# A change to a kernel

A Trainium2 kernel in raw Bass. Each change is traced through the code before it is run; then its result is given, and at the end why.

## The inputs

From the reference program:

~~~python
D_MODEL = 1024
BATCH = 1
SEQ = 1024
DEPTH = 1
CTX_LEN = 256
GRID_W = 64
D_MIX = D_MODEL
GLA_WIDTH = D_MIX // 2
CONV_WIDTH = D_MIX // 4
POOL_WIDTH = D_MIX - GLA_WIDTH - CONV_WIDTH
GLA_HEADS = 4
GLA_DV = GLA_WIDTH // GLA_HEADS
GLA_DK = GLA_DV // 2
GLA_KEY_WIDTH = GLA_HEADS * GLA_DK
GATE_RANK = 16
GATE_TAU = 16.0
CHUNK = 64
CONV_K = 3
CONV_HEADS = 4
POOL_WINDOWS = (2, 4, 8, 16)
POOL_GROUP = POOL_WIDTH // len(POOL_WINDOWS)
D_FF = 4 * D_MODEL
N_MOD = 6
EPS = 1e-6
Q_OFF = 0
K_OFF = Q_OFF + GLA_KEY_WIDTH
V_OFF = K_OFF + GLA_KEY_WIDTH
G_OFF = V_OFF + GLA_WIDTH
R_OFF = G_OFF + 2 * GATE_RANK
CB_OFF = R_OFF + GLA_WIDTH
CC_OFF = CB_OFF + CONV_WIDTH
CH_OFF = CC_OFF + CONV_WIDTH
P_OFF = CH_OFF + CONV_WIDTH
IN_COLS = P_OFF + POOL_WIDTH
kernel_name = 'hybrid_gla_conv_pool_dit_trunk'
_drawn_inputs = setup_inputs
def setup_inputs(seed: int = 0) -> dict:
    key = jax.random.key(seed)
    ks = jax.random.split(key, 20)
    f32 = jnp.float32
    nrm = lambda k, shape, s: jax.random.normal(k, shape, f32) * s
    return {
        'x': nrm(ks[0], (BATCH, SEQ, D_MODEL), 1.0),
        'c': nrm(ks[1], (BATCH, D_MODEL), 1.0),
        'ctx': nrm(ks[2], (BATCH, CTX_LEN, D_MODEL), 1.0),
        'c_ctx': nrm(ks[3], (D_MODEL,), 1.0),
        'w_mod': nrm(ks[4], (DEPTH, D_MODEL, N_MOD * D_MODEL), 0.5 * D_MODEL ** -0.5),
        'b_mod': nrm(ks[5], (DEPTH, N_MOD * D_MODEL), 0.02),
        'norm1_w': 1.0 + nrm(ks[6], (DEPTH, D_MODEL), 0.02),
        'norm2_w': 1.0 + nrm(ks[7], (DEPTH, D_MODEL), 0.02),
        'w_in': nrm(ks[8], (DEPTH, D_MODEL, IN_COLS), D_MODEL ** -0.5),
        'gla_gate_w': nrm(ks[9], (DEPTH, 2, GATE_RANK, GLA_KEY_WIDTH), GATE_RANK ** -0.5),
        'gla_gate_b': jax.random.uniform(ks[10], (DEPTH, 2, GLA_KEY_WIDTH), f32, 1.0, 5.0),
        'gla_norm_w': 1.0 + nrm(ks[11], (DEPTH, GLA_DV), 0.02),
        'conv_w': nrm(ks[12], (DEPTH, CONV_K, CONV_WIDTH), CONV_K ** -0.5),
        'pool_w': nrm(ks[13], (DEPTH, len(POOL_WINDOWS), POOL_GROUP, POOL_GROUP), POOL_GROUP ** -0.5),
        'pool_scale': 1.0 + nrm(ks[14], (DEPTH, POOL_WIDTH), 0.02),
        'w_out': nrm(ks[15], (DEPTH, D_MIX, D_MODEL), D_MIX ** -0.5),
        'w_mlp1': nrm(ks[16], (DEPTH, D_MODEL, D_FF), D_MODEL ** -0.5),
        'w_mlp2': nrm(ks[17], (DEPTH, D_FF, D_MODEL), D_FF ** -0.5),
        'final_norm_w': 1.0 + nrm(ks[18], (D_MODEL,), 0.02),
    }
def setup_inputs(seed=0):
    import zlib
    import numpy as np
    out = dict(_drawn_inputs(seed))
    spreads = {}
    factors = {'norm1_w': 6.302,
     'norm2_w': 41.263,
     'gla_gate_w': 2.749,
     'gla_norm_w': 64.0,
     'pool_scale': 64.0,
     'final_norm_w': 8.427,
     'ctx': 5.58,
     'c_ctx': 8.0,
     'gla_gate_b': 3.481}
    for name, (base, spread) in spreads.items():
        noise = np.random.default_rng([zlib.crc32(name.encode()), seed]).standard_normal(out[name].shape)
        drawn = base * np.exp(spread * noise) if base else spread * noise
        out[name] = __import__('jax').numpy.asarray(drawn.astype(out[name].dtype))
    for name, factor in factors.items():
        out[name] = (out[name] * factor).astype(out[name].dtype)
    return out
~~~

## The kernel

This version passes the check below. Parts that the changes do not touch are left out, as marked.

~~~python
from contextlib import ExitStack
import concourse.bass as bass
from concourse import mybir
F32 = mybir.dt.float32
F32R = mybir.dt.float32r
U8 = mybir.dt.uint8
U32 = mybir.dt.uint32
ALU = mybir.AluOpType
ACT = mybir.ActivationFunctionType
P = 128
D = 1024
KT = D // P
# ... lines 13 to 15 left out
HALF = 512
HEADS, DK, DV = 4, 64, 128
CH = 64
NCH = N // CH
TT = N // P
# ... lines 21 to 35 left out
M_OF = {name: m for m, name in enumerate(MAIN)}
# ... lines 37 to 44 left out
NPART = 7
ACC_A, ACC_C, ACC_B = range(3)
PARTS = ((ACC_A, 0, 0, True), (ACC_C, 1, 1, True), (ACC_A, 0, 1, False), (ACC_C, 0, 1, False),
         (ACC_A, 1, 1, False), (ACC_B, 0, 0, True), (ACC_A, 1, 0, False))
ADDS_TO = {2: 0, 3: 1, 4: 2, 6: 4}
READ_BEFORE = {3: 2, 4: 1, 5: 0}
NPROD = 2 * NPART
NMP = 16
# ... lines 53 to 60 stand in the diff
def put(tile, slot, *job):
    PLAN.setdefault((tile, slot), []).append(job)
def put_all(first, step, *jobs):
    for n, job in enumerate(jobs):
        put((first + step * n) // KT, (first + step * n) % KT, *job)
for _h in range(HEADS):
    for _i, _s in enumerate((2, 5, 7)):
# ... lines 68 to 134 left out
def hybrid_trunk(nc, wstream, wg_in, wm1, wm2, xt, ct, small_in, gw_in, out):
    ctx = ExitStack()
    with ctx:
# ... lines 138 to 184 left out
        a_sum = at("a_sum", [P, 4, P], F32, VCT1)
        ZB = area(16 * KIB)
        ZC = area(16 * KIB)
# ... lines 188 to 190 left out
        ZT = area(16 * KIB)
        ZF = cursor[0]
# ... lines 193 to 204 left out
        qe = at("qe", [P, HEADS, N], F32, ZB)
        vtok = at("vtok", [P, TT, HEADS * DV], F32, ZC)
# ... lines 207 to 214 left out
        tst = at("tst", [P, 2, NCH, DV], F32, ZT)
# ... lines 216 to 228 left out
        rso = at("rso", [P, N], F32, ZF + 14 * KIB)
# ... lines 230 to 237 left out
        ZG = ZA + 64 * KIB
# ... lines 239 to 245 left out
        held = at("held", [P, KP, P], F32, ZG + 8 * KIB)
# ... lines 247 to 275 left out
        ob = ctx.enter_context(nc.psum_tensor("ob", [P, N], F32))
        sm = ctx.enter_context(nc.psum_tensor("sm", [P, 2, HALF], F32))
        def sem(name):
            return ctx.enter_context(nc.semaphore(name))
# ... lines 280 to 331 left out
        y_normed = sem("y_normed")
# ... lines 333 to 358 left out
        w1_loaded = [sem("w1_loaded0"), sem("w1_loaded1")]
        w1_sum = sem("w1_sum")
        w1_hi = sem("w1_hi")
        w1_lo = sem("w1_lo")
# ... lines 363 to 372 left out
        hid_prod = sem("hid_prod")
# ... lines 374 to 378 left out
        t_sum = sem("t_sum")
        t_hi = sem("t_hi")
        t_lo = sem("t_lo")
# ... lines 382 to 413 left out
        def chunks_of(n):
            return range(8 * (n // 2) + n % 2, 8 * (n // 2) + 8, 2)
        def xg_count(k, half):
# ... lines 417 to 422 stand in the diff
            if k < 4:
                return y_gla(k), by_tile
            return (yconv[:, k - 4, :] if k < 6 else ypool[:, k - 6, :]), (lambda ap: ap)
# ... lines 426 to 435 left out
        def plain_banks(pair, b):
            return ob[:, :] if (pair, b) == (1, 0) else main[:, 1, :] if pair == 1 else main[:, 1 - b, :]
        def quarter1(b, i, l):
            return raw1[b][:, i, l * KP:(l + 1) * KP, :]
# ... lines 440 to 462 left out
        def stream1(pair):
            return T_MLP + 16 * (pair // 4) + 2 * (pair % 4)
        block = ctx.enter_context(nc.Block())
        @block.sync
        def _(sp):
# ... lines 468 to 523 left out
            def load_w1(pair, b, stream):
                for row in range(2):
                    sp.dma_start(raw1[b][:, row, :, :].rearrange("p k c -> p (k c)"),
                                 wstream[bass.ds(stream + row, 1)].rearrange("a p c -> p (a c)")).then_inc(w1_loaded[b], 16)
# ... lines 528 to 530 left out
            def keep_hidden(pair, j):
                sp.wait_ge(t_lo, pair * NPART + (T_AT[j] + 1))
                sp.dma_start(hidden_kept[bass.ds(pair, 1), j].rearrange("a p c -> p (a c)"),
                             stage[j][:, :, :].rearrange("p x n -> p (x n)").bitcast(F32)).then_inc(t_stored[j], 16)
# ... lines 535 to 547 left out
            sp.dma_start(raw1[1][:, 0, :, :].rearrange("p k c -> p (k c)"), wstream[stream1(1)]).then_inc(w1_loaded[1], 16)
            keep_x(2, 6, 8)
            sp.wait_ge(split_done, T_MLP + 2)
            sp.dma_start(raw1[1][:, 1, :, :].rearrange("p k c -> p (k c)"), wstream[stream1(1) + 1]).then_inc(w1_loaded[1], 16)
            sp.wait_ge(sum_made, 1 + 3 * KP)
# ... lines 553 to 573 stand in the diff
            for n in range(3):
                sp.wait_ge(x_stored[n], 16)
            sp.wait_ge(hid_prod, done + HID_AT[0] + 1)
            for m in range(4):
                load_x(m)
            sp.wait_ge(hid_prod, done + HID_AT[5] + 1)
            for m in range(4, KT):
                load_x(m)
            sp.wait_ge(w1_lo, (NMP - 2) * NPART)
            load_w2(1, last_half + 4, 1)
            for j in range(NPART):
                sp.wait_ge(t_stored[j], 16 * (NMP - 2))
            freed = {0: HID_AT[4], 2: HID_AT[3], 4: HID_AT[6]}
            for j in range(NPART):
# ... lines 588 to 590 left out
                if j in freed:
                    sp.wait_ge(hid_prod, done + freed[j] + 1)
                if j == 6:
                    sp.wait_ge(t_lo, NMP * NPART)
# ... lines 595 to 620 left out
        def _(pool):
# ... lines 622 to 625 left out
            pool.memset(gmask[:, 0:N + 1:CH], 0).then_inc(masks_made, 1)
# ... lines 627 to 629 left out
            pool.tensor_tensor(lo, wg[:, :, :], hi.bitcast(F32), ALU.subtract).then_inc(wg_split, 1)
            def split(b, n, linked):
# ... lines 632 to 634 left out
                pool.tensor_tensor(w_lo[:, b, :, :], raw[:, b, :, :], w_hi[:, b, :, :].bitcast(F32),
                                   ALU.subtract).then_inc(split_done, 1)
            def backward_states(h):
# ... lines 638 to 641 left out
                for q in range(NCH - 1):
                    c = NCH - 1 - q
                    if q >= 1:
                        pool.wait_ge(states_backward, (NCH - 1) * h + q)
                    pool.tensor_tensor(scaled_state[DK:P, :], tst[DK:P, h % 2, c, :], decay[DK:P, h, c:c + 1].broadcast_to([DK, DV]),
                                       ALU.mult).then_inc(states_scaled, 1)
                    pool.wait_ge(states_scaled, (NCH - 1) * h + q + 1)
                    pool.tensor_tensor(tst[DK:P, h % 2, c - 1, :], tst[DK:P, h % 2, c - 1, :], scaled_state[DK:P, :],
                                       ALU.add).then_inc(states_backward, 1)
            for t in range(NPROJ):
                if t == BACK_AT[0]:
                    backward_states(0)
                    pool.wait_ge(states_backward, NCH - 1)
# ... lines 655 to 660 left out
                if t >= 2 and PROJ[t - 2] in ("P0", "P1"):
# ... lines 662 to 667 left out
                    pool.tensor_tensor(y, y, upad[:, :, 9:9 + SEG], ALU.subtract).then_inc(pooled, 1)
# ... lines 669 to 675 left out
                for h in range(1, HEADS):
                    if t == BACK_AT[h]:
                        backward_states(h)
                        pool.wait_ge(states_backward, (NCH - 1) * (h + 1))
# ... lines 680 to 684 left out
            def split_pairs(first, last):
                with pool.Fori(first, last) as i:
                    for b in range(2):
                        pool.wait_ge(raw_loaded[b], i * 16 + 16)
# ... lines 689 to 712 stand in the diff
                    pool.wait_ge(w1_lo, (NMP - 3) * NPART + HID_AT[3] + 1)
                else:
                    pool.wait_ge(w2_lo, v * NPART + (4 - NPART))
                a11, a12, a21, a22 = quarter(s, 0, 0), quarter(s, 0, 1), quarter(s, 1, 0), quarter(s, 1, 1)
                sums = part_sum[:, :, :, :]
                pool.tensor_tensor(sums, a21, a22, ALU.add).then_inc(w2_sum, 1)
                pool.tensor_tensor(a21, a11, a21, ALU.subtract).then_inc(w2_sum, 1)
                pool.wait_ge(w2_sum, v * 4 + 1)
                pool.wait_ge(w2_lo, v * NPART + 1)
                pool.tensor_tensor(a11, sums, a11, ALU.subtract).then_inc(w2_sum, 1)
                pool.wait_ge(w2_sum, v * 4 + 3)
                pool.wait_ge(w2_lo, v * NPART + 2)
                pool.tensor_tensor(sums, a12, a11, ALU.subtract).then_inc(w2_sum, 1)
            part_sums(0, 0, first=True)
            part_sums(1, 1)
            with pool.Fori(1, NCK) as q:
# ... lines 729 to 731 left out
            for m in range(1, 4):
# ... lines 733 to 735 left out
                pool.tensor_tensor(sqx_sum, sqx[:, 0, :] if m == 1 else sqx_sum, sqx[:, m, :], ALU.add).then_inc(sqx_summed, 1)
# ... lines 737 to 742 left out
        def _(pe):
# ... lines 744 to 880 left out
            def scores(h, i, d):
# ... lines 882 to 885 left out
                for q in range(4):
                    for r in range(2):
                        t = slice((8 * i + 2 * q + r) * CH, (8 * i + 2 * q + r + 1) * CH)
                        keys = slice(r * CH, (r + 1) * CH)
                        for e, b in enumerate(banks):
                            rows = slice(e * DK, (e + 1) * DK)
                            ins = pe.matmul(sm[keys, b, q * P + r * CH:q * P + (r + 1) * CH], ku[rows, h, t], qe[rows, h, t],
# ... lines 893 to 895 left out
            def outputs(h, i):
                pe.wait_ge(states_decayed, 2 * h + i + 1)
                pe.wait_ge(a_ready, 2 * h + i + 1)
                if i == 0:
                    if h == 0:
                        pe.wait_ge(*ctx_freed(M_OF["K1"]))
                        pe.wait_ge(*ctx_freed(M_OF["K0"]))
                    else:
# ... lines 904 to 914 stand in the diff
                pe.wait_ge(sqo_made, h + 1)
                pe.matmul(sm[:, b, :], ones, sqo[:, i * HALF:(i + 1) * HALF], start=True, stop=True).then_inc(small_done, 1)
            def pool_product(i, half):
# ... lines 918 to 1079 left out
            def hidden_products(i, odd, nth=3):
                for n, j in enumerate(HID_ORDER):
                    acc = PARTS[j][0]
                    pe.wait_ge(w1_lo, i * NPART + (n + 1 - 2 * NPART))
# ... lines 1084 to 1101 left out
                    for kp in range(KP):
                        for m, (w, x) in enumerate(((0, 0), (0, 1), (1, 0))):
                            ins = pe.matmul(hid_bank(acc, odd), slots1[j][:, w, kp, :], parts[x][:, kp, :],
                                            start=PARTS[j][3] and kp == 0 and m == 0, stop=kp == KP - 1 and m == 2,
                                            skip_group_check=True)
                    ins.then_inc(hid_prod, 1)
# ... lines 1108 to 1114 left out
            def second_products(s, c, odd, first, between=None):
                v7, v14 = c * (2 * NPART) + s * NPART, c * (2 * NPROD) + s * NPROD
                for j, (acc, _, _, begins) in enumerate(PARTS):
                    pe.wait_ge(w2_lo, v7 + (j + 1))
                    if first and s == 0:
                        if j == 0:
                            pe.wait_ge(plain_relu, 4)
                        if j == 5:
                            pe.wait_ge(hid_relu, 3 * (NMP - 2))
                    elif first and j == 0:
                        pe.wait_ge(y_added, 3 * (NMP - 2))
# ... lines 1126 to 1129 left out
                    elif s == 1 and j == 0:
                        pe.wait_ge(x_added, c * (2 * NPROD))
                    if s == 1 and j == 1:
# ... lines 1133 to 1139 stand in the diff
                        if j in ADDS_TO:
                            pe.wait_ge(x_added, v14 + (2 * ADDS_TO[j] + q + 1))
                        for kp in range(2):
                            for n, (w, x) in enumerate(((0, 0), (0, 1), (1, 0))):
                                ins = pe.matmul(product_bank(s, acc, q), slots2[j][:, w, q, kp, :], tset[odd][j][kp][:, x, :],
                                                start=begins and kp == 0 and n == 0, stop=kp == 1 and n == 2,
                                                skip_group_check=True)
# ... lines 1147 to 1152 left out
            def last_sums(n, half):
                cols = slice(half * HALF, (half + 1) * HALF)
# ... lines 1155 to 1168 left out
        def _(act):
# ... lines 1170 to 1453 left out
            def plain_high(q):
                act.wait_ge(w1_loaded[1], 32)
# ... lines 1456 to 1461 left out
                act.activation(slots1[PLAIN[q]][:, 0, :, :], quarter1(1, q // 2, q % 2), ACT.Copy).then_inc(plain_hi, 1)
# ... lines 1463 to 1466 left out
            def w1_high(pair, n, b, first=False):
                j, v = HID_ORDER[n], pair - 2
                if j in (0, 5, 6):
                    act.wait_ge(w1_loaded[b], pair * 16 + 16 * b)
                else:
                    act.wait_ge(w1_sum, v * 4 + {1: 1, 4: 2, 2: 3, 3: 4}[j])
                if not first:
                    act.wait_ge(hid_prod, v * NPART + (n + 1 - NPART))
                elif j in (0, 5):
                    act.wait_ge(hid_done, 3)
                elif j == 2:
                    act.wait_ge(plain_read, 1)
                elif j == 1:
                    act.wait_ge(hid_done, 4)
                else:
                    act.wait_ge(sum_made, 13)
                act.activation(slots1[j][:, 0, :, :], operand1(b, j), ACT.Copy).then_inc(w1_hi, 1)
            def w2_high(u, s, j, first=False):
                if first:
                    act.wait_ge(hid_prod, (NMP - 3) * NPART + HID_AT[j] + 1)
# ... lines 1487 to 1507 left out
            def last_block(pair, odd):
                act.wait_ge(hid_prod, pair * NPART - NPART)
                relu_squared(odd, 1, 0, pair * 3 - 3, hid_bank(ACC_A, odd))
            def t_high(pair, odd, j, kind=""):
                if j in (1, 2, 4, 6):
                    act.wait_ge(t_sum, pair * 4 + {1: 1, 2: 2, 4: 3, 6: 4}[j])
                elif kind in ("first", "plain"):
                    act.wait_ge(plain_sq, 2 if kind == "first" else 4)
                else:
                    act.wait_ge(hid_sq, pair * 3 + {0: -5, 3: -4, 5: -3}[j])
                if kind == "first":
                    if j in (4, 6):
                        act.wait_ge(sum_made, 13)
# ... lines 1521 to 1527 stand in the diff
            def copy_out(i, odd, n, acc, at, row, half):
                act.wait_ge(hid_prod, i * NPART + (at + 1 - 2 * NPART))
                act.activation(hid_block(odd, row, half), hid_bank(acc, odd), ACT.Copy).then_inc(y_copied, 1)
            def first_out(i, odd):
                act.wait_ge(y_added, i * 3 - 5)
                relu_squared(odd, 0, 0, i * 3 - 5)
            def next_out(i, odd):
                act.wait_ge(y_added, i * 3 - 4)
                relu_squared(odd, 1, 1, i * 3 - 4)
            act.wait_ge(lo_made, LO_HID)
            plain_high(2)
            plain_high(3)
            plain_hidden(0, 0)
# ... lines 1541 to 1597 stand in the diff
                if last:
                    w2_high(0, 0, 0, True)
                    w2_high(0, 0, 1, True)
                else:
                    w1_high(i + 1, 0, new)
                next_out(i, odd)
                if not last:
                    w1_high(i + 1, 1, new)
                for j in T_ORDER[:2]:
                    t_high(i, odd, j, "last" if last else "")
# ... lines 1608 to 1615 stand in the diff
            period(NMP - 1, 1, "last")
            last_block(NMP - 1, 1)
            t_high(NMP - 1, 1, 2, "last")
            w2_high(0, 0, 3, True)
            t_high(NMP - 1, 1, 5, "last")
            w2_high(0, 0, 4, True)
            t_high(NMP - 1, 1, 4, "last")
            w2_high(0, 0, 5, True)
            t_high(NMP - 1, 1, 6, "last")
# ... lines 1625 to 1632 left out
            with act.Fori(1, NCK - 1) as c:
# ... lines 1634 to 1661 left out
        def _(dve):
# ... lines 1663 to 1673 left out
            tt(fold[:, :], fold[:, :], ident[:, 96:98], ALU.add).then_inc(c_ready, 1)
# ... lines 1675 to 1714 left out
            def weight_low(t):
                dve.wait_ge(hi_made, t + 1)
                tt(w_lo[:, t % 2, :, :], raw[:, t % 2, :, :], w_hi[:, t % 2, :, :].bitcast(F32),
                   ALU.subtract).then_inc(split_done, 1)
            dve.wait_ge(rs1_made, 3)
            for k in range(2):
                scale_part(k, slice(HALF, NA)).then_inc(x_scaled, 1)
            dve.wait_ge(rs1_made, 5)
            for k in range(2):
                scale_part(k, slice(0, HALF)).then_inc(x_scaled, 1)
# ... lines 1725 to 1728 left out
            ts(sq1[:, 0, N:NA], xs[:, 0, N:NA], ab1[:, 0, 3:4], ab1[:, 0, 1:2], ALU.mult, ALU.add).then_inc(x_scaled, 1)
# ... lines 1730 to 1746 left out
            tt(gw_parts[64:96, :, :], gw[64:96, :, :], gw_hi[64:96, :, :].bitcast(F32), ALU.subtract).then_inc(gw_split, 1)
# ... lines 1748 to 1753 left out
            tt(zsb[32:64, 0:N], main[0:32, 0, :], zsb[0:32, 0:N].bitcast(F32), ALU.subtract).then_inc(main_free[0], 1)
            tt(zsb[32:64, N:NA], ob[0:32, 0:NC], zsb[0:32, N:NA].bitcast(F32), ALU.subtract).then_inc(ctx_free[0], 1)
            def chain_states(h, part):
# ... lines 1757 to 1760 left out
                for q in range(steps * part, steps * (part + 1)):
                    if q >= 1:
                        dve.wait_ge(states_forward, (NCH - 1) * h + q)
                    stt(out=tst[0:DK, h % 2, q + 1, :], in0=tst[0:DK, h % 2, q, :], scalar=decay[0:DK, h, q:q + 1],
                        in1=tst[0:DK, h % 2, q + 1, :], op0=ALU.mult, op1=ALU.add).then_inc(states_forward, 1)
            def scores(h, i, d):
# ... lines 1767 to 1773 left out
                if d == 1:
                    if 2 * h + i >= 1:
                        dve.wait_ge(o_done, 2 * h + i)
                    tt(a_sum[:, :, :], a_f[:, :, :], a_b[:, :, :], ALU.add).then_inc(a_ready, 1)
                    dve.wait_ge(a_ready, 2 * h + i + 1)
# ... lines 1779 to 1785 stand in the diff
                dve.wait_ge(small_done, s + 1)
                a = COLS["bmod"][0] + (2 + MODS_EARLY[g]) * KT
                tt(mods[:, MODS_EARLY[g], :], sm[:, s % 2, 0:KT], small[:, a:a + KT], ALU.add).then_inc(small_free[s % 2], 1)
                dve.wait_ge(*small_freed(s))
                if MODS_EARLY[g] == 2:
                    link(stt(out=gain2[:, :], in0=mods[:, 2, :], scalar=1.0, in1=col("n2"), op0=ALU.add, op1=ALU.mult))
            jobs = {"ch": chain_states, "A": scores, "ns": head_sums, "md": mod_product}
            def gates(j):
                m = M_OF[f"g{j}"]
                dve.wait_ge(tile_done, m + 1)
                ts(t1[:, 0:N], main[:, m % 2, :], one_col("gb", j), 0.0, ALU.add, ALU.min)
                ts(t1[:, N:NA], ob[:, (m % 2) * HALF:(m % 2) * HALF + NC], one_col("gb", j), 0.0, ALU.add,
# ... lines 1798 to 1802 left out
                link(tt(t1[:, :], t1[:, :], t2[:, :], ALU.subtract))
# ... lines 1804 to 1812 left out
                tt(kuc[b, j, :], t2[b, N:NA], t1[b, N:NA], ALU.subtract).then_inc(gate_dif, 1)
# ... lines 1814 to 1924 left out
            def residual(m0, g, acc_made, sq_made, nth, before, between):
                dve.memset(acc2[:, :], 0.0).then_inc(acc_made, 1)
                dve.wait_ge(acc_made, 1)
                def add(i, b):
# ... lines 1929 to 1968 left out
            def low(half, n):
# ... lines 1970 to 1973 left out
                stt(out=h_lo[half][:, k, :], in0=xg[:, half, k, :], scalar=mods[:, 1, k:k + 1],
                    in1=h_hi[half][:, k, :].bitcast(F32), op0=ALU.add, op1=ALU.subtract).then_inc(lo_made, 1)
            def late_modulation(g):
                dve.wait_ge(late_turned, g + 1)
                a = COLS["bmod"][0] + (2 + MODS_LATE[g]) * KT
                tt(mods[:, MODS_LATE[g], :], ob[:, g * HALF:g * HALF + KT], small[:, a:a + KT], ALU.add).then_inc(mods_late, 1)
# ... lines 1980 to 1993 left out
            def plain_low(q):
                w = slots1[PLAIN[q]]
                dve.wait_ge(plain_hi, q + 1)
                tt(w[:, 1, :, :], quarter1(1, q // 2, q % 2), w[:, 0, :, :].bitcast(F32), ALU.subtract).then_inc(plain_lo, 1)
# ... lines 1998 to 2006 left out
            for n, k in enumerate(H_ORDER):
# ... lines 2008 to 2013 left out
            def w1_low(pair, n, b):
                j, v = HID_ORDER[n], pair - 2
                dve.wait_ge(w1_hi, v * NPART + (n + 1))
                tt(slots1[j][:, 1, :, :], operand1(b, j), slots1[j][:, 0, :, :].bitcast(F32), ALU.subtract).then_inc(w1_lo, 1)
            def part_sums1(pair, b, steps):
                v, sums = pair - 2, held[:, :, :]
                a11, a12, a21, a22 = quarter1(b, 0, 0), quarter1(b, 0, 1), quarter1(b, 1, 0), quarter1(b, 1, 1)
# ... lines 2021 to 2027 stand in the diff
                        dve.wait_ge(w1_sum, v * 4 + 1)
                        ins = tt(a21, a11, a21, ALU.subtract)
                    elif step == 2:
                        dve.wait_ge(w1_sum, v * 4 + 2)
                        dve.wait_ge(w1_lo, v * NPART + (HID_AT[0] + 1))
                        ins = tt(a11, sums, a11, ALU.subtract)
                    else:
                        dve.wait_ge(w1_sum, v * 4 + 3)
                        dve.wait_ge(w1_lo, v * NPART + (HID_AT[1] + 1))
                        ins = tt(sums, a12, a11, ALU.subtract)
                    ins.then_inc(w1_sum, 1)
            def w2_low(u, s, j):
                dve.wait_ge(w2_hi, u * NPART + (j + 1))
                tt(slots2[j][:, 1, :, :, :], operand(s, j), slots2[j][:, 0, :, :, :].bitcast(F32), ALU.subtract).then_inc(w2_lo, 1)
            def sum_low(n):
                j = SUMS[n]
                dve.wait_ge(sum_hi, n + 1)
                tt(h_sum[j][:, 1, :, :], h_raw[j][:, :, :], h_sum[j][:, 0, :, :].bitcast(F32), ALU.subtract).then_inc(sum_lo, 1)
            def sum_raw(j, half, scalars, minus):
                for k in range(KP):
                    stt(out=h_raw[j][:, k, :], in0=xg[:, half, KP + k, :], scalar=scalars[:, k:k + 1],
                        in1=minus[:, k, :], op0=ALU.add, op1=ALU.subtract).then_inc(sum_made, 1)
            def t_made(pair, odd, n, kind=""):
                b11, b12, b21, b22 = (hid_block(odd, row, half) for row in range(2) for half in range(2))
                s1, s2 = t_tmp[:, 0, :], t_tmp[:, 1, :]
                if n == 1:
                    if kind == "first":
                        dve.wait_ge(plain_sq, 2)
                    else:
                        if kind == "plain":
                            dve.wait_ge(plain_sq, 4)
                        else:
                            dve.wait_ge(y_squared, pair * 1 - 1)
                            dve.wait_ge(hid_sq, pair * 3 - 5)
                        dve.wait_ge(t_hi, pair * NPART)
                        dve.wait_ge(t_lo, pair * NPART)
                    ins = tt(s1, b12, b11, ALU.subtract)
                elif n == 2:
                    if not kind:
                        dve.wait_ge(hid_sq, pair * 3 - 4)
                    dve.wait_ge(t_sum, pair * 4 + 1)
                    ins = tt(s2, b22, s1, ALU.subtract)
                elif n == 3:
                    ins = tt(b12, b22, b12, ALU.subtract)
# ... lines 2072 to 2085 stand in the diff
                dve.wait_ge(y_copied, i * 3 + (-3 if n == 1 else -5 if n == 0 else -4))
                y = hid_block(odd, row, half)
                tt(y, y, hid_bank(acc, odd), ALU.add).then_inc(y_added, 1)
            def third_out(i, odd):
                add_out(i, odd, 2, ACC_C, 5, 0, 1)
                dve.wait_ge(y_added, i * 3 - 3)
                y = hid_block(odd, 0, 1)
                stt(out=y, in0=y, scalar=0.0, in1=y, op0=ALU.max, op1=ALU.mult).then_inc(y_squared, 1)
            tt(shift_dif[:, :], mods[:, 1, KP:KT], mods[:, 1, 0:KP], ALU.subtract).then_inc(dif_made, 1)
            tt(h_raw[1][:, :, :], xg[:, 1, 0:KP, :], xg[:, 0, 0:KP, :], ALU.subtract).then_inc(sum_made, 1)
# ... lines 2096 to 2106 left out
            sum_low(0)
            sum_low(1)
            part_sums1(2, 0, (0, 1))
# ... lines 2110 to 2153 stand in the diff
                w1_low(i, 2, odd)
# ... lines 2155 to 2176 stand in the diff
                    t_made(i, odd, 1)
                    t_low(i, odd, 0, kind)
                    w2_low(0, 0, 1)
                    t_low(i, odd, 3, kind)
                else:
# ... lines 2182 to 2189 stand in the diff
            period(NMP - 1, 1, "last")
            def read(c, s, j, pairs=(0, 1)):
                acc, row, half, _ = PARTS[j]
                cols = slice(half * HALF, (half + 1) * HALF)
                at = c * (2 * NPROD) + s * NPROD
                for q in pairs:
# ... lines 2196 to 2199 left out
                    stt(out=XR[m][:, cols], in0=product_bank(s, acc, q), scalar=mods[:, 3, m:m + 1], in1=XR[m][:, cols],
                        op0=ALU.mult, op1=ALU.add).then_inc(x_added, 1)
# ... lines 2202 to 2250 left out
            def sum_out(n, sq, m, cols):
# ... lines 2252 to 2254 left out
                tt(acc2[:, cols], acc2[:, cols], sqx[:, m, cols], ALU.add).then_inc(acc3_made, 1)
# ... lines 2256 to 2342 left out
~~~

## The check

Each version is built for the chip and then run in the instruction-level simulator with its race detector on. The run must end, and the outputs must be finite and agree with the reference within bounds. A version can fail by a data race, a semaphore race, a deadlock, NaN or inf, wrong values, a read of memory that it has not written, or a refusal by the build. The simulator fills memory that was never written with NaN and refuses most reads of bytes that still belong to an earlier tile.

## Change 1, to the kernel above

~~~diff
--- before.py
+++ after.py
@@ -53,8 +53,11 @@
 KP = KT // 2
 HID_ORDER = (0, 5, 2, 1, 4, 3, 6)
 HID_AT = {j: n for n, j in enumerate(HID_ORDER)}
-T_ORDER = (0, 3, 1, 2, 5, 4, 6)
+T_ORDER = (0, 3, 4, 1, 2, 5, 6)
 T_AT = {j: n for n, j in enumerate(T_ORDER)}
+LAST_AT = {j: n for n, j in enumerate((0, 3, 1, 2, 5, 4, 6))}
+def t_at(pair):
+    return LAST_AT if isinstance(pair, int) and pair == NMP - 1 else T_AT
 PLAIN = (0, 5, 2, 1)
 SUMS = (2, 1, 4, 6)
 PLAN = {}
@@ -417,6 +420,10 @@
             return k + 1 if k < KT - 2 else KT - 1 + 2 * half + k - (KT - 2)
         def by_tile(ap):
             return ap.rearrange("p (t e) -> p t e", e=DV)
+        def chunk_place(n):
+            return slice(n % 2 * HALF + n // 2 * CH, n % 2 * HALF + (n // 2 + 1) * CH)
+        def from_chunks(ap):
+            return ap.rearrange("p (r t e) -> p t r e", r=2, e=CH)
         def y_gla(h):
             return vtok[:, :, h * DV:(h + 1) * DV]
         def mix_block(k):
@@ -553,21 +560,28 @@
             load_w1(2, 0, stream1(2))
             sp.wait_ge(plain_lo, 4)
             load_w1(3, 1, stream1(3))
+            def load_next(i, load):
+                sp.wait_ge(w1_lo, i * NPART - NPART)
+                load()
+            load_next(2, lambda: load_w1(4, 0, stream1(4)))
             for j in T_ORDER:
                 keep_hidden(0, j)
+            for i in (3, 4):
+                for j in T_ORDER:
+                    keep_hidden(i - 2, j)
+                load_next(i, lambda: load_w1(i + 2, i % 2, stream1(i + 2)))
+            for j in T_ORDER:
+                keep_hidden(3, j)
             def period(i, load):
                 for j in T_ORDER[:5]:
                     keep_hidden(i - 1, j)
-                sp.wait_ge(w1_lo, i * NPART - NPART)
-                load()
+                load_next(i, load)
                 for j in T_ORDER[5:]:
                     keep_hidden(i - 1, j)
-            period(2, lambda: load_w1(4, 0, stream1(4)))
             with sp.Fori(0, 2) as q:
                 for b in range(4):
-                    period(q * 4 + (3 + b), lambda: load_w1(q * 4 + (5 + b), (3 + b) % 2, q * 16 + (stream1(5 + b))))
-            for i in range(11, NMP - 2):
-                period(i, lambda: load_w1(i + 2, i % 2, stream1(i + 2)))
+                    period(q * 4 + (5 + b), lambda: load_w1(q * 4 + (7 + b), (5 + b) % 2, q * 16 + (stream1(7 + b))))
+            period(NMP - 3, lambda: load_w1(NMP - 1, 1, stream1(NMP - 1)))
             last_half = T_MLP + 16 * (NFC - 1) + 8
             period(NMP - 2, lambda: load_w2(0, last_half, 1))
             done = (NMP - 3) * NPART
@@ -689,24 +703,6 @@
                         pool.wait_ge(tile_done, i * 2 + (b - 2 + M_OUT - T_OUT + 1))
                         split(b, i * 2 + (b + 1), hi_made)
             split_pairs(T_OUT // 2 + 1, T_MLP // 2)
-            def part_sums1(pair, b):
-                v = pair - 2
-                pool.wait_ge(w1_loaded[b], pair * 16 + 16 * b)
-                pool.wait_ge(w1_lo, v * NPART + (HID_AT[3] + 1 - NPART))
-                a11, a12, a21, a22 = quarter1(b, 0, 0), quarter1(b, 0, 1), quarter1(b, 1, 0), quarter1(b, 1, 1)
-                sums = held[:, :, :]
-                pool.tensor_tensor(sums, a21, a22, ALU.add).then_inc(w1_sum, 1)
-                pool.wait_ge(w1_sum, v * 4 + 1)
-                pool.tensor_tensor(a21, a11, a21, ALU.subtract).then_inc(w1_sum, 1)
-                pool.wait_ge(w1_sum, v * 4 + 2)
-                pool.wait_ge(w1_lo, v * NPART + (HID_AT[0] + 1))
-                pool.tensor_tensor(a11, sums, a11, ALU.subtract).then_inc(w1_sum, 1)
-                pool.wait_ge(w1_sum, v * 4 + 3)
-                pool.wait_ge(w1_lo, v * NPART + (HID_AT[1] + 1))
-                pool.tensor_tensor(sums, a12, a11, ALU.subtract).then_inc(w1_sum, 1)
-            with pool.Fori(2, NMP // 2) as q:
-                part_sums1(q * 2, 0)
-                part_sums1(q * 2 + 1, 1)
             def part_sums(v, s, first=False):
                 pool.wait_ge(w2_loaded[s], v * 8 + (16 - 8 * s))
                 if first:
@@ -904,11 +900,17 @@
                         pe.wait_ge(y_normed, h)
                 for q in range(4):
                     t = 4 * i + q
-                    pe.matmul(ob[:, t * P:(t + 1) * P], vtok[:, t, h * DV:(h + 1) * DV], a_sum[:, q, :],
-                              start=(q == 0), stop=False, skip_group_check=True)
-                    for n in (2 * t, 2 * t + 1):
-                        ins = pe.matmul(ob[:, n * CH:(n + 1) * CH], tst[:, h % 2, n, :], qe[:, h, n * CH:(n + 1) * CH],
-                                        start=False, stop=(q == 3 and n % 2 == 1), skip_group_check=True)
+                    for c in range(2):
+                        dv = slice(c * CH, (c + 1) * CH)
+                        for r in range(2):
+                            keys = slice(r * CH, (r + 1) * CH)
+                            pe.matmul(ob[dv, chunk_place(2 * t + r)], vtok[keys, t, h * DV + c * CH:h * DV + (c + 1) * CH],
+                                      a_sum[keys, q, keys], start=(i == 0 and q == 0), stop=False, skip_group_check=True)
+                for n in range(8 * i, 8 * i + 8):
+                    for c in range(2):
+                        dv = slice(c * CH, (c + 1) * CH)
+                        ins = pe.matmul(ob[dv, chunk_place(n)], tst[:, h % 2, n, dv], qe[:, h, n * CH:(n + 1) * CH],
+                                        start=False, stop=(i == 1 and n >= NCH - 2), skip_group_check=True)
                 ins.then_inc(o_done, 1)
             def head_sums(h, i):
                 b = begin_small(("ns", h, i))
@@ -1133,7 +1135,7 @@
                         pe.wait_ge(x_added, c * (2 * NPROD) + 12)
                     if s == 0:
                         if first:
-                            pe.wait_ge(t_lo, (NMP - 1) * NPART + T_AT[j] + 1)
+                            pe.wait_ge(t_lo, (NMP - 1) * NPART + LAST_AT[j] + 1)
                         else:
                             pe.wait_ge(t_loaded[j], c * 32)
                     for q in range(2):
@@ -1521,7 +1523,7 @@
                     elif j != 0:
                         act.wait_ge(plain_read, 1)
                 elif kind == "last":
-                    act.wait_ge(hid_prod, (NMP - 3) * NPART + (HID_AT[2 if T_AT[j] < 4 else 1] + 1))
+                    act.wait_ge(hid_prod, (NMP - 3) * NPART + (HID_AT[2 if LAST_AT[j] < 4 else 1] + 1))
                 else:
                     act.wait_ge(t_stored[j], pair * 16)
                 act.activation((stage_last if kind == "last" else stage)[j][:, 0, :], sources(odd)[j], ACT.Copy).then_inc(t_hi, 1)
@@ -1541,57 +1543,107 @@
             plain_hidden(0, 1)
             for j in SUMS:
                 sum_high(j)
+            def block_free(i, j, sums=0):
+                if sums:
+                    act.wait_ge(t_sum, i * 4 + (sums - 8))
+                act.wait_ge(t_lo, i * NPART + (T_AT[j] + 1 - 2 * NPART))
             t_high(0, 0, 0, "first")
+            t_high(0, 0, 3, "first")
             w1_high(2, 0, 0, True)
             w1_high(2, 1, 0, True)
             plain_hidden(1, 0)
-            t_high(0, 0, 3, "first")
-            t_high(0, 0, 1, "first")
             w1_high(2, 2, 0, True)
-            t_high(0, 0, 2, "first")
             w1_high(2, 3, 0, True)
+            w1_high(2, 4, 0, True)
+            block_free(4, 0, 1)
+            copy_out(2, 0, 0, ACC_A, 0, 0, 0)
             plain_hidden(1, 1)
-            act.wait_ge(t_sum, 1)
-            act.wait_ge(t_lo, T_AT[0] + 1)
-            copy_out(2, 0, 0, ACC_A, 0, 0, 0)
-            w1_high(2, 4, 0, True)
-            t_high(0, 0, 5, "first")
-            t_high(0, 0, 4, "first")
-            t_high(0, 0, 6, "first")
             w1_high(2, 5, 0, True)
             w1_high(2, 6, 0, True)
-            for j in T_ORDER[:2]:
-                t_high(1, 1, j, "plain")
-            first_out(2, 0)
-            act.wait_ge(t_lo, NPART)
+            t_high(0, 0, 4, "first")
+            block_free(4, 4)
             copy_out(2, 0, 1, ACC_A, 2, 0, 1)
+            t_high(0, 0, 1, "first")
+            t_high(0, 0, 2, "first")
             copy_out(2, 0, 2, ACC_C, 3, 1, 1)
             w1_high(3, 0, 1)
             w1_high(3, 1, 1)
+            first_out(2, 0)
+            t_high(0, 0, 5, "first")
+            next_out(2, 0)
+            t_high(0, 0, 6, "first")
+            w1_high(3, 2, 1)
+            t_high(1, 1, 0, "plain")
+            t_high(1, 1, 3, "plain")
+            w1_high(3, 3, 1)
+            block_free(4, 5)
+            last_block(2, 0)
+            w1_high(3, 4, 1)
+            block_free(3, 0, 1)
+            copy_out(3, 1, 0, ACC_A, 0, 0, 0)
+            t_high(1, 1, 4, "plain")
+            first_out(3, 1)
             t_high(1, 1, 1, "plain")
             t_high(1, 1, 2, "plain")
+            block_free(3, 4)
+            copy_out(3, 1, 1, ACC_A, 2, 0, 1)
+            w1_high(3, 5, 1)
+            w1_high(3, 6, 1)
             t_high(1, 1, 5, "plain")
-            t_high(1, 1, 4, "plain")
+            copy_out(3, 1, 2, ACC_C, 3, 1, 1)
             t_high(1, 1, 6, "plain")
-            next_out(2, 0)
-            for j in T_ORDER[:2]:
-                t_high(2, 0, j)
+            w1_high(4, 0, 0)
+            t_high(2, 0, 0)
+            t_high(2, 0, 3)
+            next_out(3, 1)
+            t_high(2, 0, 4)
+            w1_high(4, 1, 0)
+            t_high(2, 0, 1)
+            t_high(2, 0, 2)
+            w1_high(4, 2, 0)
+            last_block(3, 1)
+            block_free(4, 0, 1)
+            copy_out(4, 0, 0, ACC_A, 0, 0, 0)
+            w1_high(4, 3, 0)
+            t_high(2, 0, 5)
+            t_high(2, 0, 6)
+            w1_high(4, 4, 0)
+            first_out(4, 0)
+            block_free(4, 4)
+            copy_out(4, 0, 1, ACC_A, 2, 0, 1)
+            t_high(3, 1, 0)
+            t_high(3, 1, 3)
+            w1_high(4, 5, 0)
+            copy_out(4, 0, 2, ACC_C, 3, 1, 1)
+            t_high(3, 1, 4)
+            w1_high(4, 6, 0)
+            t_high(3, 1, 1)
+            t_high(3, 1, 2)
+            w1_high(5, 0, 1)
+            next_out(4, 0)
+            w1_high(5, 1, 1)
+            t_high(3, 1, 5)
+            t_high(3, 1, 6)
+            t_high(4, 0, 0)
+            t_high(4, 0, 3)
             def period(i, odd, kind=""):
                 prev, old, new = i - 1, 1 - odd, 1 - odd
                 last = kind == "last"
                 w1_high(i, 2, odd)
+                block_free(prev, 5)
                 last_block(prev, old)
-                act.wait_ge(t_lo, prev * NPART)
+                block_free(i, 0, 1)
                 copy_out(i, odd, 0, ACC_A, 0, 0, 0)
                 w1_high(i, 3, odd)
+                t_high(prev, old, 4)
                 t_high(prev, old, 1)
+                w1_high(i, 4, odd)
                 t_high(prev, old, 2)
-                w1_high(i, 4, odd)
-                t_high(prev, old, 5)
                 first_out(i, odd)
+                block_free(i, 4)
                 copy_out(i, odd, 1, ACC_A, 2, 0, 1)
                 w1_high(i, 5, odd)
-                t_high(prev, old, 4)
+                t_high(prev, old, 5)
                 copy_out(i, odd, 2, ACC_C, 3, 1, 1)
                 w1_high(i, 6, odd)
                 t_high(prev, old, 6)
@@ -1608,8 +1660,8 @@
                 if last:
                     t_high(i, odd, 1, "last")
                     w2_high(0, 0, 2, True)
-            period(3, 1)
-            with act.Fori(2, 7) as q:
+            period(5, 1)
+            with act.Fori(3, 7) as q:
                 period(q * 2, 0)
                 period(q * 2 + 1, 1)
             period(NMP - 2, 0)
@@ -1779,7 +1831,8 @@
             def head_sums(h, i):
                 if i == 1:
                     dve.wait_ge(rso_made, 2 * (h + 1))
-                    tt(y_gla(h), by_tile(ob[:, :]), by_tile(rso[:, :]), ALU.mult).then_inc(y_normed, 1)
+                    tt(y_gla(h).rearrange("p t (r e) -> p t r e", r=2), from_chunks(ob[:, :]), from_chunks(rso[:, :]),
+                       ALU.mult).then_inc(y_normed, 1)
                     dve.wait_ge(y_normed, h + 1)
             def mod_product(g):
                 s = S_OF[("md", g)]
@@ -2021,7 +2074,7 @@
                 for step in steps:
                     if step == 0:
                         dve.wait_ge(w1_loaded[b], pair * 16 + 16 * b)
-                        if v > 0:
+                        if not (isinstance(v, int) and v == 0):
                             dve.wait_ge(w1_lo, v * NPART + (HID_AT[3] + 1 - NPART))
                         ins = tt(sums, a21, a22, ALU.add)
                     elif step == 1:
@@ -2072,14 +2125,14 @@
                 else:
                     if not kind:
                         dve.wait_ge(hid_sq, pair * 3 - 3)
-                    dve.wait_ge(t_hi, pair * NPART + (T_AT[1] + 1))
-                    dve.wait_ge(t_lo, pair * NPART + (T_AT[1] + 1))
+                    dve.wait_ge(t_hi, pair * NPART + (t_at(pair)[1] + 1))
+                    dve.wait_ge(t_lo, pair * NPART + (t_at(pair)[1] + 1))
                     dve.wait_ge(t_sum, pair * 4 + 3)
                     ins = tt(s1, b21, s2, ALU.subtract)
                 ins.then_inc(t_sum, 1)
             def t_low(pair, odd, j, kind=""):
                 y = (stage_last if kind == "last" else stage)[j]
-                dve.wait_ge(t_hi, pair * NPART + (T_AT[j] + 1))
+                dve.wait_ge(t_hi, pair * NPART + (t_at(pair)[j] + 1))
                 tt(y[:, 1, :], sources(odd)[j], y[:, 0, :].bitcast(F32), ALU.subtract).then_inc(t_lo, 1)
             def add_out(i, odd, n, acc, at, row, half):
                 dve.wait_ge(hid_prod, i * NPART + (at + 1 - 2 * NPART))
@@ -2110,44 +2163,94 @@
             w1_low(2, 0, 0)
             part_sums1(2, 0, (2,))
             w1_low(2, 1, 0)
-            for n in (1, 2, 3):
-                t_made(0, 0, n, "first")
+            t_made(0, 0, 1, "first")
             t_low(0, 0, 0)
+            w1_low(2, 2, 0)
+            w1_low(2, 3, 0)
             dve.wait_ge(sum_made, 13)
             sum_low(2)
+            part_sums1(2, 0, (3,))
+            w1_low(2, 4, 0)
+            t_made(0, 0, 2, "first")
+            t_made(0, 0, 3, "first")
             t_low(0, 0, 3)
+            t_low(0, 0, 4)
+            sum_low(3)
+            w1_low(2, 5, 0)
+            w1_low(2, 6, 0)
+            add_out(2, 0, 0, ACC_B, 1, 0, 0)
             t_low(0, 0, 1)
-            w1_low(2, 2, 0)
             t_low(0, 0, 2)
-            w1_low(2, 3, 0)
-            part_sums1(2, 0, (3,))
+            add_out(2, 0, 1, ACC_A, 4, 1, 1)
+            part_sums1(3, 1, (0, 1))
+            w1_low(3, 0, 1)
             t_made(0, 0, 4, "first")
-            w1_low(2, 4, 0)
-            t_low(0, 0, 5)
-            add_out(2, 0, 0, ACC_B, 1, 0, 0)
-            t_low(0, 0, 4)
-            t_low(0, 0, 6)
-            w1_low(2, 5, 0)
-            part_sums1(3, 1, (0, 1))
-            sum_low(3)
-            for j in T_ORDER[:2]:
-                t_low(1, 1, j)
-            w1_low(2, 6, 0)
-            add_out(2, 0, 1, ACC_A, 4, 1, 1)
-            w1_low(3, 0, 1)
             part_sums1(3, 1, (2,))
             w1_low(3, 1, 1)
-            for n in (1, 2, 3):
-                t_made(1, 1, n, "plain")
+            t_low(0, 0, 5)
+            t_low(0, 0, 6)
+            third_out(2, 0)
+            w1_low(3, 2, 1)
+            t_made(1, 1, 1, "plain")
+            t_low(1, 1, 0)
+            w1_low(3, 3, 1)
+            part_sums1(3, 1, (3,))
+            t_made(1, 1, 2, "plain")
+            t_made(1, 1, 3, "plain")
+            t_low(1, 1, 3)
+            add_out(3, 1, 0, ACC_B, 1, 0, 0)
+            w1_low(3, 4, 1)
+            t_low(1, 1, 4)
             t_low(1, 1, 1)
             t_low(1, 1, 2)
-            third_out(2, 0)
+            w1_low(3, 5, 1)
             t_made(1, 1, 4, "plain")
+            w1_low(3, 6, 1)
             t_low(1, 1, 5)
-            t_low(1, 1, 4)
             t_low(1, 1, 6)
-            for j in T_ORDER[:2]:
-                t_low(2, 0, j)
+            t_made(2, 0, 1)
+            t_low(2, 0, 0)
+            add_out(3, 1, 1, ACC_A, 4, 1, 1)
+            part_sums1(4, 0, (0, 1))
+            w1_low(4, 0, 0)
+            t_made(2, 0, 2)
+            t_made(2, 0, 3)
+            t_low(2, 0, 3)
+            third_out(3, 1)
+            part_sums1(4, 0, (2,))
+            w1_low(4, 1, 0)
+            t_low(2, 0, 4)
+            w1_low(4, 2, 0)
+            t_low(2, 0, 1)
+            t_low(2, 0, 2)
+            w1_low(4, 3, 0)
+            part_sums1(4, 0, (3,))
+            t_made(2, 0, 4)
+            t_low(2, 0, 5)
+            t_low(2, 0, 6)
+            add_out(4, 0, 0, ACC_B, 1, 0, 0)
+            w1_low(4, 4, 0)
+            t_made(3, 1, 1)
+            t_low(3, 1, 0)
+            w1_low(4, 5, 0)
+            part_sums1(5, 1, (0, 1))
+            t_made(3, 1, 2)
+            t_made(3, 1, 3)
+            w1_low(4, 6, 0)
+            t_low(3, 1, 3)
+            t_low(3, 1, 4)
+            add_out(4, 0, 1, ACC_A, 4, 1, 1)
+            w1_low(5, 0, 1)
+            part_sums1(5, 1, (2,))
+            t_low(3, 1, 1)
+            t_low(3, 1, 2)
+            third_out(4, 0)
+            w1_low(5, 1, 1)
+            t_made(3, 1, 4)
+            t_low(3, 1, 5)
+            t_low(3, 1, 6)
+            t_low(4, 0, 0)
+            t_low(4, 0, 3)
             def period(i, odd, kind=""):
                 prev, old, new = i - 1, 1 - odd, 1 - odd
                 last = kind == "last"
@@ -2155,22 +2258,24 @@
                 for n in (1, 2, 3):
                     t_made(prev, old, n)
                 w1_low(i, 3, odd)
-                if kind == "third":
-                    part_sums1(3, 1, (3,))
-                t_low(prev, old, 1)
+                part_sums1(i, odd, (3,))
+                t_low(prev, old, 4)
                 add_out(i, odd, 0, ACC_B, 1, 0, 0)
                 w1_low(i, 4, odd)
+                t_low(prev, old, 1)
+                w1_low(i, 5, odd)
+                if not last:
+                    part_sums1(i + 1, new, (0, 1))
                 t_low(prev, old, 2)
                 t_made(prev, old, 4)
-                w1_low(i, 5, odd)
+                w1_low(i, 6, odd)
                 t_low(prev, old, 5)
-                w1_low(i, 6, odd)
-                t_low(prev, old, 4)
                 add_out(i, odd, 1, ACC_A, 4, 1, 1)
+                if not last:
+                    w1_low(i + 1, 0, new)
+                    part_sums1(i + 1, new, (2,))
                 if last:
                     w2_low(0, 0, 0)
-                else:
-                    w1_low(i + 1, 0, new)
                 t_low(prev, old, 6)
                 third_out(i, odd)
                 if last:
@@ -2182,8 +2287,8 @@
                     w1_low(i + 1, 1, new)
                     for j in T_ORDER[:2]:
                         t_low(i, odd, j)
-            period(3, 1, "third")
-            with dve.Fori(2, 7) as q:
+            period(5, 1)
+            with dve.Fori(3, 7) as q:
                 period(q * 2, 0)
                 period(q * 2 + 1, 1)
             period(NMP - 2, 0)
~~~

### Trace

1. Hunks in order.
   - `T_ORDER` becomes (0,3,4,1,2,5,6); `LAST_AT` and `t_at` keep the old order for pair 15.
   - New helpers `chunk_place` and `from_chunks` give a chunk-interleaved layout of `ob`.
   - Sync queue: `load_next` and a re-cut prologue, with semaphores `w1_lo`, `t_lo`, `t_stored`, `w1_loaded`.
   - Pool: `part_sums1` and its Fori are removed (`w1_sum`, `held`, `raw1`).
   - PE `outputs`: 64-row, 64-column tiles of `vtok`, `a_sum` and `tst` into `ob`, counted on `o_done`.
   - PE `second_products` and ACT `t_high`: `LAST_AT` in place of `T_AT`.
   - ACT: `block_free`, a new prologue through pair 4, a new `period`, and a Fori from 3.
   - DVE: `head_sums` layout, `part_sums1` guard, `t_at`, a new prologue, a new `period`.

2. `outputs` banks. Chunk n goes to column `n % 2 * 512 + n // 2 * 64`. So n=0 is at 0, n=1 at 512, n=2 at 64, n=15 at 512+448=960. Even chunks fill bank 0 and odd chunks bank 1. Could two row tiles meet in one bank? The key product for r=0 uses rows 0-63 and writes chunk 2t (bank 0). The one for r=1 uses rows 64-127 and writes chunk 2t+1 (bank 1). Each row tile keeps its own bank, which meets what the PSUM page of the Trainium skill demands of TensorE writes from different row tiles: not in the same bank at the same time. The `tst` products span all 128 rows.

3. Written bits. `start=(i == 0 and q == 0)` fires four times per head: c=0,1 with r=0,1. Each clears one bank over the two quadrants of `dv`. At i=0 the columns of chunks 0-7 are overwritten and then added to by `tst`. At i=1, chunk 8 sits at column 256 with a clear bit, so its first product overwrites. No start is repeated in a bank × quadrant, so no partial sum is lost. `stop` falls on chunks 14 and 15, one per bank, for both c.

4. Both banks are now touched at i=0. Is bank 1 free then? For h=0 both `ctx_freed` waits stand under i==0; for h>0 `pe.wait_ge(y_normed, h)` covers the whole `ob` read. Does a reader take bank 0 after i=0 alone? `pe.wait_ge(sqo_made, h + 1)` counts one squaring per head; the ACT squaring itself is left out. The printed count fits a read after both halves.

5. Off-diagonal blocks. The old product used all of `a_sum[:, q, :]`; the new one reads only [keys, q, keys]. `scores` writes only `sm[keys, b, q*P + r*CH : ...]`, the diagonal blocks, so the needed terms remain. Reading back, `from_chunks` splits r·512 + t·64 + e into (t, r, e), and `y_gla(h)` is split as t, (r e). Token 128t+64r+e matches chunk 2t+r. `rso` follows the column order of `ob` and is rearranged the same way. There is one PSUM input on VectorE, which is legal.

6. `part_sums1` owner. Pool no longer increments `w1_sum`; DVE calls cover pair 2, pair 3, pair 4 and pair 5's (0,1) and (2,) in the prologue, then (i,(3,)) in each period, and (i+1,(0,1)) and (i+1,(2,)) in each period but the last. That is four steps per pair. The guard `if not (isinstance(v, int) and v == 0)` admits a loop value. For v=1, step 0 waits `w1_lo` ≥ 7+6-7=6. In the DVE prologue `w1_low(2,5,0)` and `w1_low(2,6,0)` come before `part_sums1(3, 1, (0, 1))`, so 6 is already reached.

7. `block_free(i, j, sums)`: waits `t_sum` ≥ 4i + sums - 8 and `t_lo` ≥ 7i + T_AT[j] + 1 - 14. This names pair i-2, the earlier holder of the same hidden blocks. For i=15 in `period`: `t_sum` ≥ 53 = 4·13+1 and `t_lo` ≥ 92 = 7·13+1, both about pair 13. `copy_out` 1 writes b12 and its guard is j=4, at `t_lo` ≥ 94, the low part of the changed b12. The steady form is sound on these counts.

8. Prologue calls, with numbers. Before `copy_out(3, 1, 0, ...)` stands `block_free(3, 0, 1)`: `t_sum` ≥ 12+1-8=5 and `t_lo` ≥ 21+1-14=8. That is pair 1, step 1 and first low part, as the function's meaning requires. Before `copy_out(2, 0, 0, ...)` stands `block_free(4, 0, 1)`: `t_sum` ≥ 16+1-8=9 and `t_lo` ≥ 28+1-14=15. These are pair 2's own counts. The removed code waited `t_sum` ≥ 1 and `t_lo` ≥ T_AT[0]+1 = 1 there. Can 9 and 15 be met at this place?

9. ACT up to that wait: `t_high(0,0,0)`, `t_high(0,0,3)`, `w1_high(2,0)`, `w1_high(2,1)`, `plain_hidden(1,0)`, `w1_high(2,2)`, `w1_high(2,3)`, `w1_high(2,4)`. So `t_hi` = 2. The next `t_high`, for j=4, is issued after the wait in the same in-order queue.

10. DVE meanwhile: `t_made(0,0,1)` gives `t_sum` = 1; `t_low(0,0,0)` needs `t_hi` ≥ 1 and gives `t_lo` = 1. Then `w1_low(2,2)`, `w1_low(2,3)`, `sum_low(2)`, `part_sums1` step 3 (`w1_lo` ≥ 4 holds) and `w1_low(2,4)`. `t_made` 2 and 3 bring `t_sum` to 3. `t_low(0,0,3)` needs `t_hi` ≥ 2 and gives `t_lo` = 2. `t_low(0,0,4)` needs `t_hi` ≥ T_AT[4]+1 = 3, and `t_hi` stays at 2. DVE stops with `t_sum` = 3.

11. Could anything else raise `t_sum`? The printed increments are only those of `t_made`. The waits `pair * 4 + 1` and `pair * 4 + 3` fix four per pair starting from 0, so a ninth can only be pair 2's first step. That step itself waits `t_hi` ≥ 14, which ACT produces after the blocked wait. ACT waits for DVE and DVE waits for ACT, on every schedule. The queues reach this point through waits satisfiable from earlier work, or else block sooner, which is the same kind of fault.

12. The same index recurs: `block_free(4, 4)` before `copy_out(2, 0, 1, ...)` wants `t_lo` ≥ 17, and `block_free(4, 5)` before `last_block(2, 0)` wants 20. Both lie ahead of `t_high` calls for pair 2, so they could not be met either.

13. Remaining places. In the last period DVE takes the low parts of 0 and 3 at positions 1 and 2 under both orders, and `LAST_AT` serves `second_products`, consistent with ACT's closing sequence. SP's `load_next(2)` waits `w1_lo` ≥ 7, after pair 2's reads of `raw1[0]`. Neither adds an earlier fault.

14. Weighing: the re-tiled attention output holds by bank, bits and layout, with the ACT squaring unseen. The ACT prologue's wait for `t_sum` ≥ 9 cannot be met, because its producer needs later ACT work. This is certain on every schedule, and no race or wrong value was found that comes before it. The forecast is a run that stops with ACT and DVE waiting on each other.

Verdict before the run: it deadlocks (chance of passing: 4 in 100).

### Result

The version deadlocked.

~~~text
DeadlockException: Deadlock detected!
simulate(): machine quiescent with 33 timeline(s) still parked — deadlock:
  core 0 I-1432: parked on SemWait { wait: SyncWait { sync_type: semaphore, id: 206, ant_name: Some("w2_loaded0"), wait_mode: sem_ge_imm, wait_value: Some(16), wait_reg: None }, receive_overhead_ns: 8 }
  core 0 I-357: parked on SemWait { wait: SyncWait { sync_type: semaphore, id: 205, ant_name: Some("w1_lo"), wait_mode: sem_ge_imm, wait_value: Some(7), wait_reg: None }, receive_overhead_ns: 0 }
  core 0 I-4225: parked on SemWait { wait: SyncWait { sync_type: semaphore, id: 218, ant_name: Some("y_copied"), wait_mode: sem_ge_imm, wait_value: Some(1), wait_reg: None }, receive_overhead_ns: 29 }
  core 0 I-6595: parked on SemWait { wait: SyncWait { sync_type: semaphore, id: 223, ant_name: Some("t_sum"), wait_mode: sem_ge_imm, wait_value: Some(9), wait_reg: None }, receive_overhead_ns: 4 }
  core 0 I-8345: parked on SemWait { wait: SyncWait { sync_typ
~~~

## Trying a fix

Steps 8 to 12 found it: the parked `t_sum` ≥ 9 is 4·4+1-8 from `block_free(4, 0, 1)`, while `copy_out(2, 0, 0, ...)` needs index 2. The two calls of step 12 carry the same wrong index and need 2 too. The message is cut.

~~~diff
--- before.py
+++ after.py
@@ -1556,5 +1556,5 @@
             w1_high(2, 3, 0, True)
             w1_high(2, 4, 0, True)
-            block_free(4, 0, 1)
+            block_free(2, 0, 1)
             copy_out(2, 0, 0, ACC_A, 0, 0, 0)
             plain_hidden(1, 1)
@@ -1562,5 +1562,5 @@
             w1_high(2, 6, 0, True)
             t_high(0, 0, 4, "first")
-            block_free(4, 4)
+            block_free(2, 4)
             copy_out(2, 0, 1, ACC_A, 2, 0, 1)
             t_high(0, 0, 1, "first")
@@ -1577,5 +1577,5 @@
             t_high(1, 1, 3, "plain")
             w1_high(3, 3, 1)
-            block_free(4, 5)
+            block_free(2, 5)
             last_block(2, 0)
             w1_high(3, 4, 1)
~~~

The three guards become `t_sum` ≥ 1 with `t_lo` ≥ 1, then `t_lo` ≥ 3, then `t_lo` ≥ 6. Each names pair 0's last use of the block, and DVE reaches each with `t_high` calls already issued. Following the printed ACT, DVE and SP queues through pair 5 shows no further cycle. The left-out PE waits, the squaring of `ob` and a race hidden behind the stop remain as risks, so a pass is likely but not sure. Chance of passing: 82 in 100.

The patched version passed the check.

The run confirms that, with the three indices at 2, the kernel ends with right values and without a reported race; it was not run on a chip. The patch cures the fault: each guard still waits for pair 0's readers of the block, and nothing of the change is given up. The guards on `copy_out(2, 0, 1, ...)` and `last_block(2, 0)` were not tested alone. The printed calls for pairs 3 and 4 already carry the right index.

## Why change 1 failed

A guard on a reused buffer has to cover the previous holder's last use, and its count has to be reachable without work that its own queue issues later. `block_free(i, j, sums)` already steps back two pairs, so `i` is the pair being written. Before the change the written-out waits `act.wait_ge(t_sum, 1)`, `act.wait_ge(t_lo, T_AT[0] + 1)` and `act.wait_ge(t_lo, NPART)` named pair 0 directly.

A chip would hang too (not run): the Trainium skill's page on debugging hangs names unsatisfiable semaphore waits as a cause.

The trace in hindsight. The forecast of a deadlock was right, and steps 8 to 11 decided it. The failing run did not reach the two calls of step 12; the patched version changes both. Step 11 allowed that the queues might "block sooner"; ACT's park shows that it passed everything ahead of that wait. Step 1 counts `tst` among the 64-row tiles, but `tst[:, h % 2, n, dv]` takes all 128 rows, as step 2 has it. Step 4 rested on the left-out ACT squaring. The patched version keeps the new `ob` layout of steps 2 to 5, so the check accepts it; this settles nothing about PSUM on a chip. Step 7's steady form also stands in the patched version.

To carry over. When a helper with a built-in offset to an earlier holder replaces written-out waits in an unrolled prologue, evaluate each call's thresholds and compare them with what the producer queue can have reached at that position.
